# A change to a kernel

A Trainium2 kernel in Tile for eight cores. Each change is traced through the code before it is run; then its result is given, and at the end why.

## The inputs

From the reference program:

~~~python
D_MODEL = 1024
BATCH = 1
SEQ = 512
DEPTH = 1
N_META = 16
D_CONV_GRP = D_MODEL
CONV_WIDTH = 3
CONV_HEADS = 8
SSD_HEADS = 16
SSD_HEAD_DIM = 64
D_SSD = SSD_HEADS * SSD_HEAD_DIM
SSD_GROUPS = 4
D_STATE = 128
SSD_CONV = 4
CHUNK = 128
D_MIX = D_CONV_GRP + D_SSD
SSD_XBC = D_SSD + 2 * SSD_GROUPS * D_STATE
D_IN_PROJ = 3 * D_CONV_GRP + D_SSD + SSD_XBC + SSD_HEADS
N_EXPERTS = 32
TOP_K = 4
D_FF = D_MODEL
SWIGLU_ALPHA = 1.702
SWIGLU_LIMIT = 7.0
MOE_BLOCK = 128
EPS = 1e-5
kernel_name = "hymba_conv_ssd_moe_layer"
_drawn_inputs = setup_float32
def setup_float32(seed: int = 0) -> dict:
    key = jax.random.key(0)
    ks = jax.random.split(key, 24)
    f32 = jnp.float32
    nrm = lambda k, shp, s: jax.random.normal(k, shp, f32) * s
    dt = jnp.exp(jax.random.uniform(ks[9], (DEPTH, SSD_HEADS), f32)
                 * (jnp.log(0.1) - jnp.log(0.001)) + jnp.log(0.001))
    return {
        "x": nrm(ks[0], (BATCH, SEQ, D_MODEL), 1.0),
        "meta_tokens": nrm(ks[1], (N_META, D_MODEL), 1.0),
        "norm_mix_w": 1.0 + nrm(ks[2], (DEPTH, D_MODEL), 0.02),
        "w_in": nrm(ks[3], (DEPTH, D_MODEL, D_IN_PROJ), D_MODEL ** -0.5),
        "conv_short_w": nrm(ks[4], (DEPTH, CONV_WIDTH, D_CONV_GRP), CONV_WIDTH ** -0.5),
        "conv_norm_w": 1.0 + nrm(ks[5], (DEPTH, D_CONV_GRP), 0.02),
        "ssd_conv_w": nrm(ks[6], (DEPTH, SSD_CONV, SSD_XBC), SSD_CONV ** -0.5),
        "ssd_conv_b": nrm(ks[7], (DEPTH, SSD_XBC), 0.01),
        "ssd_dt_bias": dt + jnp.log(-jnp.expm1(-dt)),
        "ssd_a_log": jnp.log(jax.random.uniform(ks[8], (DEPTH, SSD_HEADS), f32, 1.0, 16.0)),
        "ssd_d": 1.0 + nrm(ks[10], (DEPTH, SSD_HEADS), 0.1),
        "ssd_norm_w": 1.0 + nrm(ks[11], (DEPTH, D_SSD), 0.02),
        "w_out": nrm(ks[12], (DEPTH, D_MIX, D_MODEL), D_MIX ** -0.5),
        "norm_ffn_w": 1.0 + nrm(ks[13], (DEPTH, D_MODEL), 0.02),
        "router_w": nrm(ks[14], (DEPTH, D_MODEL, N_EXPERTS), D_MODEL ** -0.5),
        "router_b": nrm(ks[15], (DEPTH, N_EXPERTS), 0.01),
        "w_gate_up": nrm(ks[16], (DEPTH, N_EXPERTS, D_MODEL, 2 * D_FF), D_MODEL ** -0.5),
        "b_gate_up": nrm(ks[17], (DEPTH, N_EXPERTS, 2 * D_FF), 0.01),
        "w_down": nrm(ks[18], (DEPTH, N_EXPERTS, D_FF, D_MODEL), D_FF ** -0.5),
        "b_down": nrm(ks[19], (DEPTH, N_EXPERTS, D_MODEL), 0.01),
        "norm_final_w": 1.0 + nrm(ks[20], (D_MODEL,), 0.02),
    }
def setup_float32(seed=0):
    import zlib
    import numpy as np
    out = dict(_drawn_inputs(seed))
    spreads = {}
    factors = {'b_gate_up': 8.0, 'b_down': 8.0, 'norm_final_w': 2.946}
    for name, (base, spread) in spreads.items():
        noise = np.random.default_rng([zlib.crc32(name.encode()), seed]).standard_normal(out[name].shape)
        drawn = base * np.exp(spread * noise) if base else spread * noise
        out[name] = __import__('jax').numpy.asarray(drawn.astype(out[name].dtype))
    for name, factor in factors.items():
        out[name] = (out[name] * factor).astype(out[name].dtype)
    return out
def setup_inputs():
    return {k: jnp.asarray(v).astype(jnp.bfloat16) for k, v in setup_float32(0).items()}
~~~

## The kernel

This version passes the check below. Parts that the changes do not touch are left out, as marked.

~~~python
from concourse import mybir
import concourse.bass as bass
ALL = ("core_a", "core_b", "hbm")
AF = mybir.ActivationFunctionType
OP = mybir.AluOpType
BF = mybir.dt.bfloat16
F32 = mybir.dt.float32
AX = mybir.AxisListType
ET = mybir.EngineType
EPS = 1e-5
C = 96
NSLOT = 8
LNEXP = "natural_log_exp_and_others"
SILU = "silu_and_others"
DBG = {}
def input_shard_spec():
    return {
        "w_gate_up": (None, ALL, None, None),
        "w_down": (None, ALL, None, None),
        "b_gate_up": (None, ALL, None),
        "b_down": (None, ALL, None),
        "conv_short_w": (None, None, ALL),
        "conv_norm_w": (None, ALL),
        "ssd_norm_w": (None, ALL),
        "ssd_dt_bias": (None, ALL),
        "ssd_a_log": (None, ALL),
        "ssd_d": (None, ALL),
    }
def kernel(tc, ins, outs):
    nc = tc.nc
    out = outs[0]
    V, A, T, G, SP = nc.vector, nc.scalar, nc.tensor, nc.gpsimd, nc.sync
    GROUPS = [list(range(8))]
    pid = nc.partition_id()
    grp = pid // 2
    def dbg(name, ap):
        if name in DBG:
            d = nc.dram_tensor("dbg_" + name, list(ap.shape), ap.dtype)
            SP.dma_start(out=d[tuple(slice(None) for _ in ap.shape)], in_=ap)
    def dep(a, b, why):
        tc.add_manual_dep(a.ins, b.ins.name,
                          mybir.DependencyInfo(mybir.DependencyClass.Sync, mybir.DependencyReason.DATA), reason=why)
    def gather_all(dst, src, stream):
        with tc.collective(replica_groups=GROUPS, shared_outs=[dst], sems=1, stream=stream) as cc:
            inc = cc.remote_dma_broadcast_einops(dst, src, remote_sem=cc.sems[0], repeat="R p f -> S p R f")
            cc.wait_inc(cc.sems[0], inc, acquire=[dst])
    with (
        tc.sbuf_pool(name="keep", bufs=1) as kp,
        tc.sbuf_pool(name="wts", bufs=NSLOT) as wp,
    ):
        hpay = [kp.tile([128, 2, 194], BF, name=f"hpay{i}") for i in range(2)]
        hall = [kp.tile([128, 8, 388], BF, name=f"hall{i}") for i in range(2)]
        vb = kp.tile([128, 72], F32, name="vb")
        rbt = kp.tile([128, 32], BF, name="rbt")
        bdn = kp.tile([4, 1024], BF, name="bdn")
        epsc = kp.tile([128, 1], F32, name="epsc")
        onec = kp.tile([128, 1], F32, name="onec")
        ones = kp.tile([128, 128], BF, name="ones")
        ident = kp.tile([128, 128], BF, name="ident")
        Us = kp.tile([128, 128], BF, name="Us")
        iota1 = kp.tile([128, C], BF, name="iota1")
        esel = kp.tile([4, 4, C], BF, name="esel")
        with (
            tc.sbuf_pool(name="mx", bufs=1) as mp,
            tc.sbuf_pool(name="sp", bufs=2) as sp_,
            tc.psum_pool(name="pm", bufs=2) as pm,
            tc.manual_schedule(engines={ET.Activation}),
        ):
            A.preload_act_table_set(LNEXP)
            X = wp.tile([128, 8192], BF, name="xslot", tag="w")
            W = wp.tile([128, 8192], BF, name="winslot", tag="w")
            xt = X[:, 0:4096].rearrange("p (t d) -> p t d", t=4)
            xn = X[:, 4096:8192].rearrange("p (t d) -> p t d", t=4)
            xm = mp.tile([16, 2, 1024], BF, name="xm", tag="acc")
            rowsA = mp.tile([32, 128], BF, name="rowsA")
            rowsB = mp.tile([72, 128], BF, name="rowsB")
            x2 = ins["x"][0].rearrange("(t p) d -> t p d", p=128)
            for t in range(4):
                SP.dma_start(out=xt[:, t], in_=x2[t])
            SP.dma_start(out=xm[:, 0], in_=ins["meta_tokens"][:, :])
            V.memset(rowsA[:], 0.0)
            A.dma_start(out=rowsA[0:8, :], in_=ins["norm_mix_w"][0].rearrange("(k p) -> k p", p=128))
            w3 = ins["w_in"][0].rearrange("(k p) e -> p k e", p=128)
            offs = {"B": 5120 + grp * 128, "C": 5632 + grp * 128, "xs": 4096 + pid * 128, "z": 3072 + pid * 128,
                    "cx": 2048 + pid * 128, "cc": 1024 + pid * 128, "cb": pid * 128}
            win = {}
# ... lines 87 to 92 left out
            G.memset(ones[:], 1.0)
            G.affine_select(out=ident[:], in_=ones[:], compare_op=OP.is_equal, fill=0.0, base=0,
                            pattern=[[-1, 128]], channel_multiplier=1)
            V.memset(epsc[:], EPS)
            V.memset(onec[:], 1.0)
            for q, off in enumerate([pid * 128, 1024 + grp * 128, 1536 + grp * 128]):
                G.dma_start(out=rowsA[8 + 4 * q:12 + 4 * q, :], in_=ins["ssd_conv_w"][0, :, bass.ds(off, 128)])
                G.dma_start(out=rowsA[20 + q:21 + q, :], in_=ins["ssd_conv_b"][:, bass.ds(off, 128)])
            dtb = mp.tile([128, 2], BF, name="dtb")
            G.dma_start(out=dtb[:], in_=ins["ssd_dt_bias"][0].partition_broadcast(128))
            alog = mp.tile([128, 2], BF, name="alog")
            G.dma_start(out=alog[:], in_=ins["ssd_a_log"][0].partition_broadcast(128))
            U = mp.tile([128, 128], BF, name="U")
            G.affine_select(out=U[:], in_=ones[:], compare_op=OP.is_ge, fill=0.0, base=0,
                            pattern=[[1, 128]], channel_multiplier=-1)
            Ls = mp.tile([128, 128], BF, name="Ls")
            G.affine_select(out=Ls[:], in_=ones[:], compare_op=OP.is_gt, fill=0.0, base=0,
                            pattern=[[-1, 128]], channel_multiplier=1)
            zb = mp.tile([128, 256], BF, name="zb")
            G.memset(zb[:], 0.0)
            NEG = mp.tile([128, 2, 128], BF, name="NEG")
# ... lines 114 to 119 left out
            dcb = mp.tile([128, 1], BF, name="dcb")
            for h in range(2):
                G.dma_start(out=dcb[64 * h:64 * h + 64, :], in_=ins["ssd_d"][0, h:h + 1].partition_broadcast(64))
            wo = mp.tile([128, 16, 128], BF, name="wo")
            SP.dma_start(out=wo[:], in_=ins["w_out"][0].rearrange("(k p) e -> p k e", p=128)[:, :, bass.ds(pid * 128, 128)])
            xcol = mp.tile([128, 4, 128], BF, name="xcol")
            SP.dma_start(out=xcol[:], in_=ins["x"][0].rearrange("(t p) d -> p t d", p=128)[:, :, bass.ds(pid * 128, 128)])
            rwc = mp.tile([128, 32], BF, name="rwc")
# ... lines 128 to 140 left out
            def wload(e, part):
                w = wp.tile([128, 8192], BF, name=f"w{e}_{part}", tag="w")
                if part < 2:
                    w3_ = w[:].rearrange("p (k f) -> p k f", k=4)
                    src = ins["w_gate_up"][0, e].rearrange("(k p) f -> p k f", p=128)[:, 4 * part:4 * part + 4]
                else:
                    w3_ = w[:].rearrange("p (k f) -> p k f", k=8)
                    src = ins["w_down"][0, e].rearrange("(k p) f -> p k f", p=128)
                step = 1 if part < 2 else 2
                for k in range(4):
                    prev.append(SP.dma_start(out=w3_[:, step * k:step * k + step], in_=src[:, step * k:step * k + step]))
# ... lines 152 to 155 left out
            def wnext(n):
                for _ in range(n):
                    wload(*pieces.pop(0))
            wnext(NSLOT - 2)
            va = mp.tile([128, 32], F32, name="va")
            diag = mp.tile([128, 15, 128], BF, name="diag")
            nT = mp.tile([128, 8, 528], BF, name="nT", tag="nT")
            uT = {q: mp.tile([128, 531], BF, name="u_" + q) for q in ("B", "C", "xs")}
            sT = {q: mp.tile([128, 528], BF, name="s_" + q) for q in ("B", "C", "xs")}
            for q in uT:
                V.memset(uT[q][:, 0:3], 0.0)
            cxs = mp.tile([128, 528], BF, name="cxs", tag="cxs")
            uc = mp.tile([128, 530], BF, name="uc")
            V.memset(uc[:, 0:2], 0.0)
            cbs = mp.tile([128, 512], BF, name="cbs")
            zs = mp.tile([128, 512], BF, name="zs")
            pva = pm.tile([128, 32], BF, name="pva", tag="tr")
            T.transpose(pva[:, 0:8], rowsA[0:8, :], ident[0:8, 0:8])
            V.tensor_copy(va[:, 0:8], pva[:, 0:8])
            ss = mp.tile([128, 5], F32, name="ss")
            rs = mp.tile([128, 5], F32, name="rs")
            tiles = [(1, xt[:, 0], xn[:, 0], 128, 16), (0, xm[:, 0], xm[:, 1], 16, 0)] + \
                    [(t + 1, xt[:, t], xn[:, t], 128, 16 + 128 * t) for t in range(1, 4)]
            for i, x_, xn_, P, off in tiles:
                A.activation(out=xn_, in_=x_, func=AF.Square, accum_out=ss[:P, i:i + 1])
                A.activation(out=rs[:P, i:i + 1], in_=ss[:P, i:i + 1], func=AF.Ln, scale=1.0 / 1024, bias=epsc[:P])
                A.activation(out=rs[:P, i:i + 1], in_=rs[:P, i:i + 1], func=AF.Exp, scale=-0.5)
                V.tensor_scalar(out=xn_, in0=x_, scalar1=rs[:P, i:i + 1], scalar2=None, op0=OP.mult)
                pt = pm.tile([128, 8, 128], BF, name="pt", tag="tr")
                for k in range(8):
                    T.transpose(pt[:, k, 0:P], xn_[:, 128 * k:128 * k + 128], ident[:P, :P])
                V.tensor_tensor(out=nT[:, :, off:off + P], in0=pt[:, :, 0:P],
                                in1=va[:, 0:8].unsqueeze(2).to_broadcast([128, 8, P]), op=OP.mult)
            dbg("nT", nT[:])
            halves = [(0, 272), (272, 528)]
            def proj(nme, lo, hi):
                ps = pm.tile([128, 512], F32, name="ps_" + nme, tag="pj")
                for k in range(8):
                    T.matmul(ps[:, 0:hi - lo], win[nme][:, k], nT[:, k, lo:hi], start=(k == 0), stop=(k == 7))
                return ps
            def conv(nme, q, lo, hi):
                ps = pm.tile([128, 512], F32, name="pc_" + nme, tag="pj")
                for k in range(4):
                    T.matmul(ps[:, 0:hi - lo], diag[:, 4 * q + k], uT[nme][:, lo + k:hi + k], start=(k == 0), stop=(k == 3))
                A.activation(out=sT[nme][:, lo:hi], in_=ps[:, 0:hi - lo], func=AF.Silu, bias=va[:, 20 + q:21 + q])
            lo, hi = halves[0]
            for nme in ("B", "C", "xs"):
                ps = proj(nme, lo, hi)
                A.copy(uT[nme][:, 3 + lo:3 + hi], ps[:, 0:hi - lo])
            pdt = pm.tile([128, 5, 2], F32, name="pdt", tag="pd", bufs=1)
            for i, x_, xn_, P, off in tiles:
                for k in range(8):
                    T.matmul(pdt[:P, i, :], nT[:, k, off:off + P], wdt[:, k, :], start=(k == 0), stop=(k == 7))
            dtr = mp.tile([128, 5, 2], F32, name="dtr")
# ... lines 210 to 212 left out
            dta = mp.tile([128, 5, 2], F32, name="dta")
            V.scalar_tensor_tensor(out=dta[:], in0=dtr[:], scalar=-1.0, in1=dtr[:], op0=OP.mult, op1=OP.min)
            aexp = mp.tile([128, 2], F32, name="aexp")
# ... lines 216 to 218 left out
            dt1 = mp.tile([128, 5, 2], F32, name="dt1")
            V.scalar_tensor_tensor(out=dt1[:], in0=dtr[:], scalar=0.0, in1=dta[:], op0=OP.max, op1=OP.add)
            dt = mp.tile([128, 5, 2], F32, name="dt")
# ... lines 222 to 224 left out
            da = mp.tile([128, 5, 2], F32, name="da")
            V.scalar_tensor_tensor(out=da[:], in0=dt[:], scalar=-1.0, in1=aexp[:].unsqueeze(1).to_broadcast([128, 5, 2]),
                                   op0=OP.mult, op1=OP.mult)
            dah = mp.tile([128, 5, 2], BF, name="dah")
            V.tensor_copy(dah[:], da[:])
            dal = mp.tile([128, 5, 2], BF, name="dal")
            V.tensor_tensor(out=dal[:], in0=da[:], in1=dah[:], op=OP.subtract)
            dabh = mp.tile([128, 8, 128], BF, name="dabh", tag="d1")
            V.tensor_copy(dabh[:], dah[:, 1:5].rearrange("p c h -> p (c h)").unsqueeze(2).to_broadcast([128, 8, 128]))
            dabl = mp.tile([128, 8, 128], BF, name="dabl", tag="d2")
            V.tensor_copy(dabl[:], dal[:, 1:5].rearrange("p c h -> p (c h)").unsqueeze(2).to_broadcast([128, 8, 128]))
            pcol = pm.tile([128, 2, 10], F32, name="pcol", tag="pd", bufs=1)
            dhf, dlf = dah[:].rearrange("p c h -> p (c h)"), dal[:].rearrange("p c h -> p (c h)")
            T.matmul(pcol[:, 0], U[:], dhf, start=True, stop=False)
            T.matmul(pcol[:, 0], U[:], dlf, start=False, stop=True)
            T.matmul(pcol[:, 1], Ls[:], dhf, start=True, stop=False)
            T.matmul(pcol[:, 1], Ls[:], dlf, start=False, stop=True)
            nacs = mp.tile([128, 10], F32, name="nacs")
            V.tensor_scalar(out=nacs[:], in0=pcol[:, 0], scalar1=-1.0, scalar2=None, op0=OP.mult)
            dte = mp.tile([128, 5, 2], F32, name="dte")
            A.activation(out=dte[:].rearrange("p c h -> p (c h)"), in_=pcol[:, 1], func=AF.Exp)
            V.tensor_tensor(out=dte[:], in0=dte[:], in1=dt[:], op=OP.mult)
            eab = mp.tile([128, 4, 2, 2, 128], BF, name="eab")
            for c in range(1, 5):
                pab = pm.tile([128, 2, 2, 128], F32, name="pab", tag="sm")
                for h in range(2):
                    i = 2 * (c - 1) + h
                    T.matmul(pab[:, 0, h], dabh[:, i], U[:], start=True, stop=False)
                    T.matmul(pab[:, 0, h], dabl[:, i], U[:], start=False, stop=True)
                for h in range(2):
                    i = 2 * (c - 1) + h
                    T.matmul(pab[:, 1, h], dabh[:, i], U[:], start=True, stop=False)
                    T.matmul(pab[:, 1, h], dabl[:, i], U[:], start=False, stop=False)
                    T.matmul(pab[:, 1, h], ident[:], NEG[:, h], start=False, stop=True)
                A.activation(out=eab[:, c - 1, 0], in_=pab[:, 0], func=AF.Exp)
                for h in range(2):
                    A.activation(out=eab[:, c - 1, 1, h], in_=pab[:, 1, h], func=AF.Exp, bias=nacs[:, 2 * c + h:2 * c + h + 1])
            dbg("dt", dt[:])
            pva2 = pm.tile([128, 32], BF, name="pva2", tag="tr")
            T.transpose(pva2[:], rowsA[:], ident[0:32, 0:32])
            V.tensor_copy(va[:, 8:32], pva2[:, 8:32])
            for q in range(3):
                for k in range(4):
                    i = 4 * q + k
                    V.tensor_scalar(out=diag[:, i], in0=ident[:], scalar1=va[:, 8 + i:9 + i], scalar2=None, op0=OP.mult)
            A.preload_act_table_set(SILU)
            for q, nme in enumerate(("xs", "B", "C")):
                conv(nme, q, *halves[0])
            lo, hi = halves[1]
            for nme in ("B", "C", "xs"):
                ps = proj(nme, lo, hi)
                A.copy(uT[nme][:, 3 + lo:3 + hi], ps[:, 0:hi - lo])
            for q, nme in enumerate(("xs", "B", "C")):
                conv(nme, q, *halves[1])
            for lo, hi in halves:
                ps = proj("z", lo, hi)
                l2 = max(lo, 16)
                A.activation(out=zs[:, l2 - 16:hi - 16], in_=ps[:, l2 - lo:hi - lo], func=AF.Silu)
            A.preload_act_table_set(LNEXP)
            for i in range(12, 15):
                V.tensor_scalar(out=diag[:, i], in0=ident[:], scalar1=va[:, 11 + i:12 + i], scalar2=None, op0=OP.mult)
            dcf = mp.tile([128, 1], F32, name="dcf")
            V.tensor_copy(dcf[:], dcb[:])
            py = pm.tile([128, 512], F32, name="py", tag="py", bufs=1)
            st = mp.tile([128, 128], F32, name="st")
            ysp = [mp.tile([128, 260], BF, name=f"ysp{i}") for i in range(2)]
            ysall = mp.tile([128, 2, 8, 260], BF, name="ysall", tag="nT")
            ycp = mp.tile([128, 512], BF, name="ycp")
            ycall = mp.tile([128, 8, 512], BF, name="ycall")
            stb_box = [None]
            def chunk(c):
                lo, P = (0, 16) if c == 0 else (16 + 128 * (c - 1), 128)
                stb = stb_box[0]
                ptx = pm.tile([128, 2, 128], BF, name="ptx", tag="tr")
                T.transpose(ptx[:P, 0], sT["xs"][:, lo:lo + P], ident[:])
                px3 = ptx[:P, 0].rearrange("s (h p) -> s h p", h=2)
                if c < 4:
                    xdd = sp_.tile([128, 2, 64], BF, name="xdd")
                    bsb = sp_.tile([128, 128], BF, name="bsb")
                    T.transpose(ptx[:P, 1], sT["B"][:, lo:lo + P], ident[:])
                    A.copy(bsb[:P], ptx[:P, 1])
                    V.tensor_tensor(out=xdd[:P], in0=px3, in1=dte[:P, c].unsqueeze(2).to_broadcast([P, 2, 64]), op=OP.mult)
                    pst = pm.tile([128, 128], F32, name="pst", tag="sm")
                    T.matmul(pst[:], bsb[:P], xdd[:P].rearrange("s h p -> s (h p)"), start=True, stop=True)
                if c > 0:
                    xdt = sp_.tile([128, 2, 64], BF, name="xdt")
                    V.tensor_tensor(out=xdt[:P], in0=px3, in1=dt[:P, c].unsqueeze(2).to_broadcast([P, 2, 64]), op=OP.mult)
                    pcb = pm.tile([128, 128], F32, name="pcb", tag="sm")
                    T.matmul(pcb[:], sT["B"][:, lo:lo + 128], sT["C"][:, lo:lo + 128], start=True, stop=True)
                    M = sp_.tile([128, 2, 128], BF, name="M")
                    V.tensor_tensor(out=M[:], in0=eab[:, c - 1, 1], in1=pcb[:].unsqueeze(1).to_broadcast([128, 2, 128]), op=OP.mult)
                    Cs = sp_.tile([128, 2, 128], BF, name="Cs")
                    V.tensor_tensor(out=Cs[:], in0=eab[:, c - 1, 0], in1=sT["C"][:, lo:lo + 128].unsqueeze(1).to_broadcast([128, 2, 128]), op=OP.mult)
                    yo = 128 * (c - 1)
                    for h in range(2):
                        o = py[64 * h:64 * h + 64, yo:yo + 128]
                        T.matmul(o, xdt[:, h], M[:, h], start=True, stop=False)
                        T.matmul(o, stb[:, 64 * h:64 * h + 64], Cs[:, h], start=False, stop=True)
                if c < 4:
                    stb = sp_.tile([128, 128], BF, name="stb")
                    if c == 0:
                        V.tensor_copy(st[:], pst[:])
                    else:
                        for h in range(2):
                            s_ = slice(64 * h, 64 * h + 64)
                            V.scalar_tensor_tensor(out=st[:, s_], in0=st[:, s_], scalar=eab[:, c - 1, 0, h, 127:128], in1=pst[:, s_],
                                                   op0=OP.mult, op1=OP.add)
                    V.tensor_copy(stb[:], st[:])
                    stb_box[0] = stb
            def gated(i):
                lo = 256 * i
                y2 = mp.tile([128, 256], F32, name=f"y2_{i}", tag="d1")
                V.scalar_tensor_tensor(out=y2[:], in0=sT["xs"][:, 16 + lo:272 + lo], scalar=dcf[:], in1=py[:, lo:lo + 256], op0=OP.mult, op1=OP.add)
                yz = sp_.tile([128, 256], BF, name="yz")
                V.tensor_tensor(out=yz[:], in0=y2[:], in1=zs[:, lo:lo + 256], op=OP.mult)
                V.tensor_scalar(out=ysp[i][:, 0:256], in0=yz[:], scalar1=va[:, 27:28], scalar2=None, op0=OP.mult)
                sq = sp_.tile([128, 256], BF, name="sq")
                A.activation(out=sq[:], in_=yz[:], func=AF.Square)
                psq = pm.tile([128, 2], F32, name="psq", tag="sm")
                for t in range(2):
                    T.matmul(psq[:, t:t + 1], sq[:, 128 * t:128 * t + 128], ones[:, 0:1], start=True, stop=True)
                pay = ysp[i][:, 256:260].rearrange("p (t j) -> p t j", j=2)
                V.tensor_copy(pay[:, :, 0], psq[:])
                V.tensor_tensor(out=pay[:, :, 1], in0=psq[:], in1=pay[:, :, 0], op=OP.subtract)
                gather_all(ysall[:, i], ysp[i][:], f"ys{i}")
            for c in range(3):
                chunk(c)
            gated(0)
            for lo, hi in halves:
                ps = proj("cx", lo, hi)
                A.copy(cxs[:, lo:hi], ps[:, 0:hi - lo])
                ps = proj("cc", lo, hi)
                V.tensor_tensor(out=uc[:, 2 + lo:2 + hi], in0=ps[:, 0:hi - lo], in1=cxs[:, lo:hi], op=OP.mult)
                ps = proj("cb", lo, hi)
                l2 = max(lo, 16)
                A.copy(cbs[:, l2 - 16:hi - 16], ps[:, l2 - lo:hi - lo])
            for c in range(3, 5):
                chunk(c)
            pcv = pm.tile([128, 512], F32, name="pcv", tag="pj")
            for k in range(3):
                T.matmul(pcv[:], diag[:, 12 + k], uc[:, 16 + k:528 + k], start=(k == 0), stop=(k == 2))
            yc = mp.tile([128, 512], BF, name="yc")
            V.tensor_tensor(out=yc[:], in0=pcv[:], in1=cbs[:], op=OP.mult)
            sqc = mp.tile([128, 512], BF, name="sqc", tag="cxs")
            A.activation(out=sqc[:], in_=yc[:], func=AF.Square)
            psc = pm.tile([128, 512], F32, name="psc", tag="pj")
            T.matmul(psc[:], ones[:], sqc[:], start=True, stop=True)
            ln = mp.tile([128, 512], F32, name="ln", tag="d2")
            A.activation(out=ln[:], in_=psc[:], func=AF.Ln, scale=1.0 / 128, bias=epsc[:])
            A.activation(out=ln[:], in_=ln[:], func=AF.Exp, scale=-0.5)
            V.scalar_tensor_tensor(out=ycp[:], in0=yc[:], scalar=va[:, 26:27], in1=ln[:], op0=OP.mult, op1=OP.mult)
            gather_all(ycall[:], ycp[:], "yc")
            gated(1)
            dbg("ycp", ycp[:]); dbg("ysp0", ysp[0][:])
            pvb = pm.tile([128, 72], BF, name="pvb", tag="tr")
            T.transpose(pvb[:], rowsB[:], ident[0:72, 0:72])
            V.tensor_copy(vb[:], pvb[:])
            acc = mp.tile([128, 4, 128], F32, name="acc", tag="acc")
            for i in range(2):
                pcw = pm.tile([128, 2, 128], F32, name="pcw", tag="pd", bufs=1)
                for t2 in range(2):
                    t = 2 * i + t2
                    for k in range(8):
                        T.matmul(pcw[:, t2], ycall[:, k, 128 * t:128 * t + 128], wo[:, k], start=(k == 0), stop=(k == 7))
                V.tensor_tensor(out=acc[:, 2 * i:2 * i + 2], in0=pcw[:], in1=xcol[:, 2 * i:2 * i + 2], op=OP.add)
                sg = sp_.tile([128, 4, 2], F32, name="sg")
                V.tensor_reduce(out=sg[:], in_=ysall[:, i, :, 256:260].rearrange("p (g r) (t j) -> p g t r j", r=2, j=2),
                                axis=AX.XY, op=OP.add)
                rg = sp_.tile([128, 4, 2], F32, name="rg")
                A.activation(out=rg[:], in_=sg[:], func=AF.Ln, scale=1.0 / 256, bias=epsc[:])
                A.activation(out=rg[:], in_=rg[:], func=AF.Exp, scale=-0.5)
                hp = hpay[i]
                hsq = sp_.tile([128, 2], F32, name="hsq")
                sqj = sp_.tile([128, 128], BF, name="sqj")
                pht = pm.tile([128, 2, 128], BF, name="pht", tag="tr")
                hT = sp_.tile([128, 2, 128], BF, name="hT")
                plg = pm.tile([128, 2, 32], F32, name="plg", tag="sm")
                for t2 in range(2):
                    t = 2 * i + t2
                    pw = pm.tile([128, 4, 128], F32, name="pw", tag="pj")
                    for g in range(4):
                        for r in range(2):
                            k = 2 * g + r
                            T.matmul(pw[:, g], ysall[:, i, k, 128 * t2:128 * t2 + 128], wo[:, 8 + k], start=(r == 0), stop=(r == 1))
                    for g in range(4):
                        o = hp[:, t2, 0:128] if g == 3 else acc[:, t]
                        V.scalar_tensor_tensor(out=o, in0=pw[:, g], scalar=rg[:, g, t2:t2 + 1], in1=acc[:, t], op0=OP.mult, op1=OP.add)
                    T.transpose(pht[:, t2], hp[:, t2, 0:128], ident[:])
                    V.tensor_scalar(out=hT[:, t2], in0=pht[:, t2], scalar1=va[:, 28:29], scalar2=None, op0=OP.mult)
                    A.activation(out=sqj[:], in_=hp[:, t2, 0:128], func=AF.Square, accum_out=hsq[:, t2:t2 + 1])
                    T.matmul(plg[:, t2], hT[:, t2], rwc[:], start=True, stop=True)
                V.tensor_copy(hp[:, :, 160], hsq[:])
                V.tensor_tensor(out=hp[:, :, 193], in0=hsq[:], in1=hp[:, :, 160], op=OP.subtract)
                V.tensor_copy(hp[:, :, 128:160], plg[:])
                V.tensor_tensor(out=hp[:, :, 161:193], in0=plg[:], in1=hp[:, :, 128:160], op=OP.subtract)
                gather_all(hall[i][:], hp[:].rearrange("p t f -> p (t f)"), f"h{i}")
            dbg("hpay0", hpay[0][:])
        with tc.sbuf_pool(name="moe", bufs=1) as ep:
            wfin = ep.tile([32, 1024], BF, name="wfin")
            G.dma_start(out=wfin[:], in_=ins["norm_final_w"][:].partition_broadcast(32))
            hv = [hall[i][:].rearrange("p r (t f) -> p r t f", t=2) for i in range(2)]
            gl = ep.tile([128, 4, 4], F32, name="gl")
            mk = ep.tile([128, 4, 4], BF, name="mk")
            rsf = ep.tile([128, 4], F32, name="rsf")
            S = ep.tile([128, 4, 4, C], BF, name="S")
            gm = ep.tile([128, 4, 32], F32, name="gm")
            lg = ep.tile([128, 4, 32], F32, name="lg")
            m8 = ep.tile([128, 4, 8], F32, name="m8")
            nm = ep.tile([128, 4], F32, name="nm")
            gs = ep.tile([128, 4], F32, name="gs")
            with tc.psum_pool(name="pr", bufs=2) as pr:
                for i in range(2):
                    pl = pr.tile([128, 2, 33], F32, name="pl", tag="pl")
# ... lines 438 to 458 left out
                ppos = pr.tile([128, 4, 4], F32, name="ppos", tag="pos", bufs=1)
# ... lines 460 to 462 left out
                posm = ep.tile([128, 4, 4], F32, name="posm")
                V.scalar_tensor_tensor(out=posm[:], in0=ppos[:], scalar=1.0, in1=mk[:], op0=OP.add, op1=OP.mult)
            A.preload_act_table_set(SILU)
            g17 = ep.tile([128, 4, 4], F32, name="g17")
# ... lines 467 to 471 left out
            ST = ep.tile([C, 4, 4, 128], BF, name="ST")
            ysb = [ep.tile([C, 1024], BF, name=f"ysb{e}") for e in range(4)]
            part = [ep.tile([128, 2, 1024], BF, name=f"part{i}") for i in range(2)]
# ... lines 475 to 479 left out
            ):
                def combine(es, base):
                    n = 0
                    for t in range(4):
                        for hf in range(2):
                            o = part[t // 2][:, t % 2, 512 * hf:512 * hf + 512]
                            ps = pyy.tile([128, 512], F32, name="pcomb", tag="y")
# ... lines 487 to 499 left out
                for e in range(4):
                    xg = ew.tile([128, 8, C], BF, name="xg")
                    for dq in range(2):
                        px = pq.tile([128, 4, C], F32, name="px", tag="q")
# ... lines 504 to 508 left out
                    Ge = ew.tile([128, 4, C], BF, name="Ge")
# ... lines 510 to 512 left out
                    pst2 = pq.tile([C, 4, 128], BF, name="pst2", tag="q")
# ... lines 514 to 517 left out
                    gl_ = ew.tile([128, 8, C], BF, name="gl_")
                    ln_ = ew.tile([128, 8, C], BF, name="ln_")
                    for fq in range(2):
                        for which in range(2):
                            hps = ph.tile([128, 4, C], F32, name="hps", tag="h")
# ... lines 523 to 535 left out
                    sg_ = ew.tile([128, 8, C], BF, name="sg_")
                    A.activation(out=sg_[:], in_=gl_[:], func=AF.Silu, scale=1.702)
                    V.tensor_scalar(out=ln_[:], in0=ln_[:], scalar1=7.0, scalar2=-7.0, op0=OP.min, op1=OP.max)
                    act = ew.tile([128, 8, C], BF, name="act")
                    V.scalar_tensor_tensor(out=act[:].rearrange("p a c -> p (a c)"), in0=ln_[:].rearrange("p a c -> p (a c)"), scalar=1.0,
                                           in1=sg_[:].rearrange("p a c -> p (a c)"), op0=OP.add, op1=OP.mult)
                    for hf in range(2):
                        yps = pyy.tile([C, 512], F32, name="yps", tag="y")
# ... lines 544 to 559 left out
            moe = [ep.tile([32, 1024], BF, name=f"moe{i}") for i in range(2)]
            fo = [ep.tile([32, 1024], BF, name=f"fo{i}") for i in range(2)]
            s3 = [ep.tile([32, 1], F32, name=f"s3{i}") for i in range(2)]
            fall = [ep.tile([128, 2, 1024], BF, name=f"fall{i}") for i in range(2)]
# ... lines 564 to 579 left out
~~~

## The check

Each version is built for the chip and then run in the instruction-level simulator with its race detector on. The run must end, and the outputs must be finite and agree with the reference within bounds. A version can fail by a data race, a semaphore race, a deadlock, NaN or inf, wrong values, a read of memory that it has not written, or a refusal by the build. The simulator fills memory that was never written with NaN and refuses most reads of bytes that still belong to an earlier tile. Tile gives a tile its slot at its first write; tiles of one tag take their slots in the order in which the code first writes them, while other ready work may be reordered; a deadlock over slots is found when the kernel is built. The race detector takes semaphore waits and drains, with what follows from them, as order. Queue order serves between TensorE's matmuls and transposes, except in the row-tile case below; on another engine it does not order a compute instruction's write after an earlier compute instruction's read, whatever the distance. It also counts as data races, when nothing orders them, two engines on one PSUM bank and 32-partition quadrant, reads included; two matmuls from different row tiles of one tiling mode into one bank and quadrant; and two Pool instructions in which different Q7 cores both read or both write the same 16 partitions, the cores being counted from each operand's start partition. A wait on an engine's compute instruction covers its earlier compute instructions. Most reads of SBUF or PSUM bytes last written under another tensor's name are refused, padding included.

## Change 1, to the kernel above

~~~diff
--- before.py
+++ after.py
@@ -5,6 +5,7 @@
 OP = mybir.AluOpType
 BF = mybir.dt.bfloat16
 F32 = mybir.dt.float32
+FH = mybir.dt.float16
 AX = mybir.AxisListType
 ET = mybir.EngineType
 EPS = 1e-5
@@ -49,7 +50,6 @@
         tc.sbuf_pool(name="wts", bufs=NSLOT) as wp,
     ):
         hpay = [kp.tile([128, 2, 194], BF, name=f"hpay{i}") for i in range(2)]
-        hall = [kp.tile([128, 8, 388], BF, name=f"hall{i}") for i in range(2)]
         vb = kp.tile([128, 72], F32, name="vb")
         rbt = kp.tile([128, 32], BF, name="rbt")
         bdn = kp.tile([4, 1024], BF, name="bdn")
@@ -70,8 +70,9 @@
             X = wp.tile([128, 8192], BF, name="xslot", tag="w")
             W = wp.tile([128, 8192], BF, name="winslot", tag="w")
             xt = X[:, 0:4096].rearrange("p (t d) -> p t d", t=4)
-            xn = X[:, 4096:8192].rearrange("p (t d) -> p t d", t=4)
+            xn = X[:, 4096:8192].bitcast(FH).rearrange("p (t d) -> p t d", t=4)
             xm = mp.tile([16, 2, 1024], BF, name="xm", tag="acc")
+            id16 = mp.tile([128, 128], FH, name="id16")
             rowsA = mp.tile([32, 128], BF, name="rowsA")
             rowsB = mp.tile([72, 128], BF, name="rowsB")
             x2 = ins["x"][0].rearrange("(t p) d -> t p d", p=128)
@@ -93,6 +94,7 @@
             G.memset(ones[:], 1.0)
             G.affine_select(out=ident[:], in_=ones[:], compare_op=OP.is_equal, fill=0.0, base=0,
                             pattern=[[-1, 128]], channel_multiplier=1)
+            V.tensor_copy(id16[:], ident[:])
             V.memset(epsc[:], EPS)
             V.memset(onec[:], 1.0)
             for q, off in enumerate([pid * 128, 1024 + grp * 128, 1536 + grp * 128]):
@@ -159,31 +161,31 @@
             wnext(NSLOT - 2)
             va = mp.tile([128, 32], F32, name="va")
             diag = mp.tile([128, 15, 128], BF, name="diag")
-            nT = mp.tile([128, 8, 528], BF, name="nT", tag="nT")
-            uT = {q: mp.tile([128, 531], BF, name="u_" + q) for q in ("B", "C", "xs")}
-            sT = {q: mp.tile([128, 528], BF, name="s_" + q) for q in ("B", "C", "xs")}
+            nT = mp.tile([128, 8, 528], FH, name="nT", tag="nT")
+            uT = {q: mp.tile([128, 531], FH, name="u_" + q) for q in ("B", "C", "xs")}
+            sT = {q: mp.tile([128, 528], FH, name="s_" + q) for q in ("B", "C", "xs")}
             for q in uT:
                 V.memset(uT[q][:, 0:3], 0.0)
-            cxs = mp.tile([128, 528], BF, name="cxs", tag="cxs")
-            uc = mp.tile([128, 530], BF, name="uc")
+            cxs = mp.tile([128, 528], FH, name="cxs", tag="cxs")
+            uc = mp.tile([128, 530], FH, name="uc")
             V.memset(uc[:, 0:2], 0.0)
-            cbs = mp.tile([128, 512], BF, name="cbs")
-            zs = mp.tile([128, 512], BF, name="zs")
+            cbs = mp.tile([128, 512], FH, name="cbs")
+            zs = mp.tile([128, 512], FH, name="zs")
             pva = pm.tile([128, 32], BF, name="pva", tag="tr")
             T.transpose(pva[:, 0:8], rowsA[0:8, :], ident[0:8, 0:8])
             V.tensor_copy(va[:, 0:8], pva[:, 0:8])
             ss = mp.tile([128, 5], F32, name="ss")
             rs = mp.tile([128, 5], F32, name="rs")
-            tiles = [(1, xt[:, 0], xn[:, 0], 128, 16), (0, xm[:, 0], xm[:, 1], 16, 0)] + \
+            tiles = [(1, xt[:, 0], xn[:, 0], 128, 16), (0, xm[:, 0], xm[:, 1].bitcast(FH), 16, 0)] + \
                     [(t + 1, xt[:, t], xn[:, t], 128, 16 + 128 * t) for t in range(1, 4)]
             for i, x_, xn_, P, off in tiles:
                 A.activation(out=xn_, in_=x_, func=AF.Square, accum_out=ss[:P, i:i + 1])
                 A.activation(out=rs[:P, i:i + 1], in_=ss[:P, i:i + 1], func=AF.Ln, scale=1.0 / 1024, bias=epsc[:P])
                 A.activation(out=rs[:P, i:i + 1], in_=rs[:P, i:i + 1], func=AF.Exp, scale=-0.5)
                 V.tensor_scalar(out=xn_, in0=x_, scalar1=rs[:P, i:i + 1], scalar2=None, op0=OP.mult)
-                pt = pm.tile([128, 8, 128], BF, name="pt", tag="tr")
+                pt = pm.tile([128, 8, 128], FH, name="pt", tag="tr")
                 for k in range(8):
-                    T.transpose(pt[:, k, 0:P], xn_[:, 128 * k:128 * k + 128], ident[:P, :P])
+                    T.transpose(pt[:, k, 0:P], xn_[:, 128 * k:128 * k + 128], id16[:P, :P])
                 V.tensor_tensor(out=nT[:, :, off:off + P], in0=pt[:, :, 0:P],
                                 in1=va[:, 0:8].unsqueeze(2).to_broadcast([128, 8, P]), op=OP.mult)
             dbg("nT", nT[:])
@@ -244,7 +246,7 @@
             dte = mp.tile([128, 5, 2], F32, name="dte")
             A.activation(out=dte[:].rearrange("p c h -> p (c h)"), in_=pcol[:, 1], func=AF.Exp)
             V.tensor_tensor(out=dte[:], in0=dte[:], in1=dt[:], op=OP.mult)
-            eab = mp.tile([128, 4, 2, 2, 128], BF, name="eab")
+            eab = kp.tile([128, 4, 2, 2, 128], FH, name="eab", tag="hall0")
             for c in range(1, 5):
                 pab = pm.tile([128, 2, 2, 128], F32, name="pab", tag="sm")
                 for h in range(2):
@@ -287,33 +289,35 @@
             V.tensor_copy(dcf[:], dcb[:])
             py = pm.tile([128, 512], F32, name="py", tag="py", bufs=1)
             st = mp.tile([128, 128], F32, name="st")
-            ysp = [mp.tile([128, 260], BF, name=f"ysp{i}") for i in range(2)]
-            ysall = mp.tile([128, 2, 8, 260], BF, name="ysall", tag="nT")
-            ycp = mp.tile([128, 512], BF, name="ycp")
-            ycall = mp.tile([128, 8, 512], BF, name="ycall")
+            yspw = [mp.tile([128, 130], F32, name=f"ysp{i}") for i in range(2)]
+            ysp = [w_[:].bitcast(FH) for w_ in yspw]
+            ysw = mp.tile([128, 2, 8, 130], F32, name="ysall", tag="nT")
+            ysall = ysw[:].bitcast(FH)
+            ycp = mp.tile([128, 512], FH, name="ycp")
+            ycall = mp.tile([128, 8, 512], FH, name="ycall")
             stb_box = [None]
             def chunk(c):
                 lo, P = (0, 16) if c == 0 else (16 + 128 * (c - 1), 128)
                 stb = stb_box[0]
-                ptx = pm.tile([128, 2, 128], BF, name="ptx", tag="tr")
-                T.transpose(ptx[:P, 0], sT["xs"][:, lo:lo + P], ident[:])
+                ptx = pm.tile([128, 2, 128], FH, name="ptx", tag="tr")
+                T.transpose(ptx[:P, 0], sT["xs"][:, lo:lo + P], id16[:])
                 px3 = ptx[:P, 0].rearrange("s (h p) -> s h p", h=2)
                 if c < 4:
-                    xdd = sp_.tile([128, 2, 64], BF, name="xdd")
-                    bsb = sp_.tile([128, 128], BF, name="bsb")
-                    T.transpose(ptx[:P, 1], sT["B"][:, lo:lo + P], ident[:])
+                    xdd = sp_.tile([128, 2, 64], FH, name="xdd")
+                    bsb = sp_.tile([128, 128], FH, name="bsb")
+                    T.transpose(ptx[:P, 1], sT["B"][:, lo:lo + P], id16[:])
                     A.copy(bsb[:P], ptx[:P, 1])
                     V.tensor_tensor(out=xdd[:P], in0=px3, in1=dte[:P, c].unsqueeze(2).to_broadcast([P, 2, 64]), op=OP.mult)
                     pst = pm.tile([128, 128], F32, name="pst", tag="sm")
                     T.matmul(pst[:], bsb[:P], xdd[:P].rearrange("s h p -> s (h p)"), start=True, stop=True)
                 if c > 0:
-                    xdt = sp_.tile([128, 2, 64], BF, name="xdt")
+                    xdt = sp_.tile([128, 2, 64], FH, name="xdt")
                     V.tensor_tensor(out=xdt[:P], in0=px3, in1=dt[:P, c].unsqueeze(2).to_broadcast([P, 2, 64]), op=OP.mult)
                     pcb = pm.tile([128, 128], F32, name="pcb", tag="sm")
                     T.matmul(pcb[:], sT["B"][:, lo:lo + 128], sT["C"][:, lo:lo + 128], start=True, stop=True)
-                    M = sp_.tile([128, 2, 128], BF, name="M")
+                    M = sp_.tile([128, 2, 128], FH, name="M")
                     V.tensor_tensor(out=M[:], in0=eab[:, c - 1, 1], in1=pcb[:].unsqueeze(1).to_broadcast([128, 2, 128]), op=OP.mult)
-                    Cs = sp_.tile([128, 2, 128], BF, name="Cs")
+                    Cs = sp_.tile([128, 2, 128], FH, name="Cs")
                     V.tensor_tensor(out=Cs[:], in0=eab[:, c - 1, 0], in1=sT["C"][:, lo:lo + 128].unsqueeze(1).to_broadcast([128, 2, 128]), op=OP.mult)
                     yo = 128 * (c - 1)
                     for h in range(2):
@@ -321,7 +325,7 @@
                         T.matmul(o, xdt[:, h], M[:, h], start=True, stop=False)
                         T.matmul(o, stb[:, 64 * h:64 * h + 64], Cs[:, h], start=False, stop=True)
                 if c < 4:
-                    stb = sp_.tile([128, 128], BF, name="stb")
+                    stb = sp_.tile([128, 128], FH, name="stb")
                     if c == 0:
                         V.tensor_copy(st[:], pst[:])
                     else:
@@ -335,7 +339,7 @@
                 lo = 256 * i
                 y2 = mp.tile([128, 256], F32, name=f"y2_{i}", tag="d1")
                 V.scalar_tensor_tensor(out=y2[:], in0=sT["xs"][:, 16 + lo:272 + lo], scalar=dcf[:], in1=py[:, lo:lo + 256], op0=OP.mult, op1=OP.add)
-                yz = sp_.tile([128, 256], BF, name="yz")
+                yz = sp_.tile([128, 256], FH, name="yz")
                 V.tensor_tensor(out=yz[:], in0=y2[:], in1=zs[:, lo:lo + 256], op=OP.mult)
                 V.tensor_scalar(out=ysp[i][:, 0:256], in0=yz[:], scalar1=va[:, 27:28], scalar2=None, op0=OP.mult)
                 sq = sp_.tile([128, 256], BF, name="sq")
@@ -343,10 +347,8 @@
                 psq = pm.tile([128, 2], F32, name="psq", tag="sm")
                 for t in range(2):
                     T.matmul(psq[:, t:t + 1], sq[:, 128 * t:128 * t + 128], ones[:, 0:1], start=True, stop=True)
-                pay = ysp[i][:, 256:260].rearrange("p (t j) -> p t j", j=2)
-                V.tensor_copy(pay[:, :, 0], psq[:])
-                V.tensor_tensor(out=pay[:, :, 1], in0=psq[:], in1=pay[:, :, 0], op=OP.subtract)
-                gather_all(ysall[:, i], ysp[i][:], f"ys{i}")
+                V.tensor_copy(yspw[i][:, 128:130], psq[:])
+                gather_all(ysw[:, i], yspw[i][:], f"ys{i}")
             for c in range(3):
                 chunk(c)
             gated(0)
@@ -363,7 +365,7 @@
             pcv = pm.tile([128, 512], F32, name="pcv", tag="pj")
             for k in range(3):
                 T.matmul(pcv[:], diag[:, 12 + k], uc[:, 16 + k:528 + k], start=(k == 0), stop=(k == 2))
-            yc = mp.tile([128, 512], BF, name="yc")
+            yc = mp.tile([128, 512], FH, name="yc")
             V.tensor_tensor(out=yc[:], in0=pcv[:], in1=cbs[:], op=OP.mult)
             sqc = mp.tile([128, 512], BF, name="sqc", tag="cxs")
             A.activation(out=sqc[:], in_=yc[:], func=AF.Square)
@@ -375,11 +377,18 @@
             V.scalar_tensor_tensor(out=ycp[:], in0=yc[:], scalar=va[:, 26:27], in1=ln[:], op0=OP.mult, op1=OP.mult)
             gather_all(ycall[:], ycp[:], "yc")
             gated(1)
-            dbg("ycp", ycp[:]); dbg("ysp0", ysp[0][:])
+            dbg("ycp", ycp[:]); dbg("ysp0", yspw[0][:])
             pvb = pm.tile([128, 72], BF, name="pvb", tag="tr")
             T.transpose(pvb[:], rowsB[:], ident[0:72, 0:72])
             V.tensor_copy(vb[:], pvb[:])
+            rwf = mp.tile([128, 32], F32, name="rwf")
+            V.tensor_scalar(out=rwf[:], in0=rwc[:], scalar1=va[:, 28:29], scalar2=None, op0=OP.mult)
+            rwh = mp.tile([128, 32], BF, name="rwh")
+            V.tensor_copy(rwh[:], rwf[:])
+            rwl = mp.tile([128, 32], BF, name="rwl")
+            V.tensor_tensor(out=rwl[:], in0=rwf[:], in1=rwh[:], op=OP.subtract)
             acc = mp.tile([128, 4, 128], F32, name="acc", tag="acc")
+            hall = [kp.tile([128, 8, 388], BF, name=f"hall{i}", tag=f"hall{i}") for i in range(2)]
             for i in range(2):
                 pcw = pm.tile([128, 2, 128], F32, name="pcw", tag="pd", bufs=1)
                 for t2 in range(2):
@@ -388,16 +397,17 @@
                         T.matmul(pcw[:, t2], ycall[:, k, 128 * t:128 * t + 128], wo[:, k], start=(k == 0), stop=(k == 7))
                 V.tensor_tensor(out=acc[:, 2 * i:2 * i + 2], in0=pcw[:], in1=xcol[:, 2 * i:2 * i + 2], op=OP.add)
                 sg = sp_.tile([128, 4, 2], F32, name="sg")
-                V.tensor_reduce(out=sg[:], in_=ysall[:, i, :, 256:260].rearrange("p (g r) (t j) -> p g t r j", r=2, j=2),
-                                axis=AX.XY, op=OP.add)
+                sgv = ysw[:, i, :, 128:130].rearrange("p (g r) t -> p g r t", r=2)
+                V.tensor_tensor(out=sg[:], in0=sgv[:, :, 0], in1=sgv[:, :, 1], op=OP.add)
                 rg = sp_.tile([128, 4, 2], F32, name="rg")
                 A.activation(out=rg[:], in_=sg[:], func=AF.Ln, scale=1.0 / 256, bias=epsc[:])
                 A.activation(out=rg[:], in_=rg[:], func=AF.Exp, scale=-0.5)
                 hp = hpay[i]
                 hsq = sp_.tile([128, 2], F32, name="hsq")
                 sqj = sp_.tile([128, 128], BF, name="sqj")
-                pht = pm.tile([128, 2, 128], BF, name="pht", tag="tr")
-                hT = sp_.tile([128, 2, 128], BF, name="hT")
+                pht = pm.tile([128, 2, 128], FH, name="pht", tag="tr")
+                h16 = sp_.tile([128, 2, 128], FH, name="h16")
+                hT = sp_.tile([128, 2, 128], FH, name="hT")
                 plg = pm.tile([128, 2, 32], F32, name="plg", tag="sm")
                 for t2 in range(2):
                     t = 2 * i + t2
@@ -407,12 +417,14 @@
                             k = 2 * g + r
                             T.matmul(pw[:, g], ysall[:, i, k, 128 * t2:128 * t2 + 128], wo[:, 8 + k], start=(r == 0), stop=(r == 1))
                     for g in range(4):
-                        o = hp[:, t2, 0:128] if g == 3 else acc[:, t]
+                        o = h16[:, t2] if g == 3 else acc[:, t]
                         V.scalar_tensor_tensor(out=o, in0=pw[:, g], scalar=rg[:, g, t2:t2 + 1], in1=acc[:, t], op0=OP.mult, op1=OP.add)
-                    T.transpose(pht[:, t2], hp[:, t2, 0:128], ident[:])
-                    V.tensor_scalar(out=hT[:, t2], in0=pht[:, t2], scalar1=va[:, 28:29], scalar2=None, op0=OP.mult)
-                    A.activation(out=sqj[:], in_=hp[:, t2, 0:128], func=AF.Square, accum_out=hsq[:, t2:t2 + 1])
-                    T.matmul(plg[:, t2], hT[:, t2], rwc[:], start=True, stop=True)
+                    A.copy(hp[:, t2, 0:128], h16[:, t2])
+                    T.transpose(pht[:, t2], h16[:, t2], id16[:])
+                    V.tensor_copy(hT[:, t2], pht[:, t2])
+                    A.activation(out=sqj[:], in_=h16[:, t2], func=AF.Square, accum_out=hsq[:, t2:t2 + 1])
+                    T.matmul(plg[:, t2], hT[:, t2], rwh[:], start=True, stop=False)
+                    T.matmul(plg[:, t2], hT[:, t2], rwl[:], start=False, stop=True)
                 V.tensor_copy(hp[:, :, 160], hsq[:])
                 V.tensor_tensor(out=hp[:, :, 193], in0=hsq[:], in1=hp[:, :, 160], op=OP.subtract)
                 V.tensor_copy(hp[:, :, 128:160], plg[:])
~~~

### Trace

1. Hunks in order.
- `FH = mybir.dt.float16` is added.
- The two `hall` tiles leave the top of `kp`.
- `xn` becomes an FH bitcast of the upper half of `X`; a new `id16` goes in `mp`.
- `V.tensor_copy(id16[:], ident[:])` is added.
- `nT`, `uT`, `sT`, `cxs`, `uc`, `cbs`, `zs`, `pt` become FH; `xm[:, 1]` is bitcast; the input transposes use `id16`.
- `eab` moves to `kp`, FH, tag `hall0`.
- `yspw` and `ysw` are F32 with FH views; `ycp`, `ycall` become FH.
- In `chunk`, `ptx`, `xdd`, `bsb`, `xdt`, `M`, `Cs`, `stb` become FH.
- In `gated`, `yz` becomes FH, the square sums travel as F32, and the gather moves `ysw`.
- `yc` becomes FH.
- New `rwf`, `rwh`, `rwl`; `hall` is recreated with tags `hall0`, `hall1`.
- `tensor_reduce` becomes an add; `h16` is new; the router uses two matmuls.

2. Views of `X`. `X[:, 4096:8192]` is 4096 two-byte elements, so the FH view keeps 4 by 1024. Is a byte of `xn` read before it is written? `A.activation(out=xn_, ... Square)` writes it, `tensor_scalar` then rewrites it, and the transposes read it. For meta, `xm[:, 1].bitcast(FH)` is [16, 1024] with P = 16. The storage tile is the same, so no foreign name enters. Squares of unit-scale draws are a few tens at most, far under the fp16 limit of 65504.

3. `id16`. G writes `ident`, V copies it, T reads it after V. Trip i=1 uses `id16[:128,:128]`, trip i=0 `id16[:16,:16]`, the last trip again 128. `pt` is 8*128*2 = 2048 bytes, one bank, as with BF. Do the transposes land correctly? The Trainium skill's PSUM page says 2-byte transposes write pairs in one word; each run is 16 or 128 elements, even, starting at a multiple of 256 bytes, so every element lands at its own address. Input, identity and output share FH.

4. Mixed operands. `win`, `diag`, `wdt`, `wo` and `rwh` stay BF while `nT`, `uT`, `uc`, `ycall`, `ysall` and `hT` are FH. Could the build refuse BF against FH in one matmul? Both are 2-byte types and the output is F32 in PSUM. The Trainium skill does not say whether they may be mixed. No printed line forbids it, so this remains a risk of unknown size rather than a finding.

5. `eab` and `hall0`. `eab` holds 4*2*2*128*2 = 4096 bytes; `hall0` holds 8*388*2 = 6208, the slot's size. First writes: the `eab` activations precede `gather_all(hall[0][:], ...)`, and `hall[0]` is created later, so tag order agrees. Readers of `eab`: for c = 1 the `M`, `Cs` and state decay; for c = 2 and c = 3 the same; for c = 4 only `M` and `Cs`. All stand before the i = 0 gather, so the release never waits on something behind the gather. `hall1` has a tag to itself.

6. Can a peer's broadcast land in `hall0` while this core still reads `eab`? The gather declares `shared_outs=[dst]`, making the destination a tracked output of the collective, and Tile's release of `eab` precedes its first write. Reaching the h0 payload also needs `ysall` and `ycall` from all cores. Core r sends h0 only after its own yc and ys0 waits, and each peer sends yc from `ycp`, written after its V work for chunk 4 in code order. Issue order alone is not relied upon; the tracked shared destination is what closes this. All 6208 bytes per partition come from eight 388-element payloads, leaving no old `eab` byte readable under the new name.

7. `yspw`. FH elements 0:256 fill bytes 0 to 511; F32 elements 128:130 fill bytes 512 to 519. The row is 130*4 = 520 bytes, fully written before the gather. `ysw` is 2*8*130*4 = 8320 bytes and fits under `nT`'s 8*528*2 = 8448. Does gathering ys0 before the cx, cc, cb projections, which still read `nT`, make a new cycle? Tag, order and sender are unaltered by the diff; those projections need `nT`, `win` and PSUM, none of which waits for `ysw`. Its first reader is the final loop.

8. The sum. `ysw[:, i, :, 128:130]` is [128, 8, 2]; the rearrangement gives [128, 4, 2, 2]; indices 0 and 1 of r give [128, 4, 2] each, matching `sg`. Formerly high plus low parts were summed over r and j; the F32 value now replaces that pair. The quantity is equal.

9. `chunk` in FH. For c = 0, P = 16 and rows 0:16 of `ptx`, `bsb`, `xdd` are written and contracted. `stb` from c = 0 feeds c = 1, and c = 3's feeds c = 4. Both matmuls into `o` have FH pairs. The decay scalar `eab[:, c - 1, 0, h, 127:128]` is an fp16 pointer scalar; the Trainium skill's Vector page allows a [P, 1] operand of any 2-byte dtype. Exponents are at most zero, since `da` is negative and the masked part is added through `NEG`, so `eab` stays within 1. Masked entries underflow to zero, finite.

10. Router. `va[:, 28:29]` is filled by `va[:, 8:32]` long before `rwf`. `rwh` plus `rwl` recovers `rwf` closely; the weight is applied to the same contraction row as before, so h·(w·r) equals (h·w)·r. For t2 = 0, start then stop; t2 = 1 starts afterwards. The second start clears bits over the bank, but the first group is already complete, so its data stays.

11. `h16`. V writes it at g = 3; `A.copy` fills `hp[:, t2, 0:128]`, T transposes, A squares. Manual order on Activation is copy then square, both needing only V's result. `hp` columns 128 to 193 are written as before, so the gather payload of 194 per t2 is complete.

12. Space. `mp` loses 4096 bytes for `eab` and gains 256 + 128 + 64 + 64; `sp_` gains 2*512 for `h16`. `kp` needs no more, as `hall0` sets that slot. The net is a decrease of about 2.5 KiB. No PSUM tag grows.

13. Left-out lines read `hall` through `hv` and cannot be judged; its layout, BF type and pool are unaltered. fp16 has more mantissa bits, so values should move toward the reference. The riskiest new access is the broadcast into `hall0` over `eab`, closed by the tracked `shared_outs=[dst]` and the earlier release; the remaining doubt is the mixed matmul types. No fault was found, and a pass is forecast.

Verdict before the run: it passes the check (chance of passing: 77 in 100).

### Result

The version passed the check.

## Why change 1 passed

A near version produced NaN or inf:

~~~text
concourse.bass_interp.WorkerFailure: Worker process crashed during simulation: 3 (exit code 1), 4 (exit code 1), 5 (exit code 1), 6 (exit code 1), 7 (exit code 1), 8 (exit code 1)
Worker 3 raised bass_rust.NonfiniteError: ysp0_594 has 10 nan elements, 0.030048076923076924%
(The other workers' errors are in this exception's `raised`, and on stderr.)
~~~

From that version to this one:

~~~diff
--- before.py
+++ after.py
@@ -290,6 +290,8 @@
             py = pm.tile([128, 512], F32, name="py", tag="py", bufs=1)
             st = mp.tile([128, 128], F32, name="st")
-            ysp = [mp.tile([128, 260], FH, name=f"ysp{i}") for i in range(2)]
-            ysall = mp.tile([128, 2, 8, 260], FH, name="ysall", tag="nT")
+            yspw = [mp.tile([128, 130], F32, name=f"ysp{i}") for i in range(2)]
+            ysp = [w_[:].bitcast(FH) for w_ in yspw]
+            ysw = mp.tile([128, 2, 8, 130], F32, name="ysall", tag="nT")
+            ysall = ysw[:].bitcast(FH)
             ycp = mp.tile([128, 512], FH, name="ycp")
             ycall = mp.tile([128, 8, 512], FH, name="ycall")
@@ -346,6 +348,6 @@
                 for t in range(2):
                     T.matmul(psq[:, t:t + 1], sq[:, 128 * t:128 * t + 128], ones[:, 0:1], start=True, stop=True)
-                V.tensor_copy(ysp[i][:, 256:260].bitcast(F32), psq[:])
-                gather_all(ysall[:, i], ysp[i][:], f"ys{i}")
+                V.tensor_copy(yspw[i][:, 128:130], psq[:])
+                gather_all(ysw[:, i], yspw[i][:], f"ys{i}")
             for c in range(3):
                 chunk(c)
@@ -376,5 +378,5 @@
             gather_all(ycall[:], ycp[:], "yc")
             gated(1)
-            dbg("ycp", ycp[:]); dbg("ysp0", ysp[0][:])
+            dbg("ycp", ycp[:]); dbg("ysp0", yspw[0][:])
             pvb = pm.tile([128, 72], BF, name="pvb", tag="tr")
             T.transpose(pvb[:], rowsB[:], ident[0:72, 0:72])
@@ -396,5 +398,5 @@
                 V.tensor_tensor(out=acc[:, 2 * i:2 * i + 2], in0=pcw[:], in1=xcol[:, 2 * i:2 * i + 2], op=OP.add)
                 sg = sp_.tile([128, 4, 2], F32, name="sg")
-                sgv = ysall[:, i, :, 256:260].bitcast(F32).rearrange("p (g r) t -> p g r t", r=2)
+                sgv = ysw[:, i, :, 128:130].rearrange("p (g r) t -> p g r t", r=2)
                 V.tensor_tensor(out=sg[:], in0=sgv[:, :, 0], in1=sgv[:, :, 1], op=OP.add)
                 rg = sp_.tile([128, 4, 2], F32, name="rg")
~~~

The square sums now travel as raw F32 words next to fp16 data, so one buffer is seen under two types. The near version declared `ysp` as `FH` with 260 columns and put the sums in with `ysp[i][:, 256:260].bitcast(F32)`. Its run stopped at `ysp0_594 has 10 nan elements, 0.030048076923076924%`. 128 × 260 is 33280, and 10 / 33280 is exactly that percentage, so the elements were counted as fp16, the dtype of the view `ysp[i][:]` through which the gather reads them. They are low halves of the F32 words: those 16 bits are arbitrary mantissa, and about one pattern in 32 reads as fp16 NaN, some 8 of the tile's 128 × 2 = 256 words. A high half would read so only for a sum of 2^121 or more, and a NaN in the fp16 columns would have stopped the version that passed with the same bytes, whose matmuls read them through the fp16 view `ysall`.

Here `yspw` is `mp.tile([128, 130], F32, ...)` and the fp16 columns are the view `ysp = [w_[:].bitcast(FH) for w_ in yspw]`. The reverse reading is safe: an F32 NaN or inf needs eight exponent ones, which fill the high half's five fp16 exponent bits, so that fp16 would itself be NaN or inf. Finite fp16 pairs therefore read as finite F32. `ysw` is F32 likewise, and `gather_all(ysw[:, i], yspw[i][:], ...)` sends the same 520 bytes. The deciding rule is that finiteness is judged by the dtype of the view through which an instruction or a DMA reads the bytes; the count in the message agrees with it. The bytes are the same either way, so a chip would not be harmed by the near form (not run).

The trace in hindsight. Step 7 recounted the 520-byte row and the 8320 bytes under 8448, but asked only about space, full writing and cycles. It never asked under which dtype the mixed bytes are checked for NaN, which is the place the near version broke. The pass settles the doubt of step 4 for the build and the simulator: bf16 against fp16 matmul operands were accepted; the chip is not run. It also clears in the simulator the `hall0` reuse of steps 5 and 6. Step 9 rested partly on left-out lines, since the filling of `NEG` is not printed.

To carry over. When raw F32 words are packed into a 16-bit float tile, check the dtype of each view through which the bytes are read, since the simulator tests them for NaN in that dtype; declaring the tile F32, moving the whole row through its F32 view and viewing only its fp16 part by bitcast keeps finite data finite under that test.
